# A change to a kernel

A Trainium2 kernel in raw Bass. Each change is traced through the code before it is run; then its result is given, and at the end why.

## The inputs

From the reference program:

~~~python
D_MODEL = 2048
BATCH = 1
SEQ = 512
DEPTH = 1
D_HEAD = 64
N_ATTN_HEADS = D_MODEL // 256
D_VALUE = 2 * D_HEAD
ATTN_WIDTH = N_ATTN_HEADS * D_VALUE
CONV_WIDTH = D_MODEL // 2
CONV_SIZE = 3
Q_BLOCK = 128
ROPE_THETA = 10000.0
NORM_EPS = 1e-5
DEEPNORM_ALPHA = (2.0 * DEPTH) ** 0.25
DEEPNORM_BETA = (8.0 * DEPTH) ** -0.25
SEG_WIDTHS = (ATTN_WIDTH, ATTN_WIDTH, ATTN_WIDTH, ATTN_WIDTH,
              CONV_WIDTH, CONV_WIDTH, CONV_WIDTH, CONV_WIDTH,
              D_MODEL, D_MODEL)
IN_WIDTH = sum(SEG_WIDTHS)
SEG_SPLITS = tuple(int(v) for v in np.cumsum(SEG_WIDTHS)[:-1])
kernel_name = "hybrid_diffattn_shortconv_gated_deepnorm"
_drawn_inputs = setup_inputs
def setup_inputs(seed: int = 0) -> dict:
    key = jax.random.key(seed)
    ks = jax.random.split(key, 20)
    f32 = jnp.float32
    L, D = DEPTH, D_MODEL
    nrm = lambda k, shape: jax.random.normal(k, shape, f32)
    x = nrm(ks[0], (BATCH, SEQ, D))
    c = nrm(ks[1], (BATCH, D))
    positions = jnp.broadcast_to(jnp.arange(SEQ, dtype=jnp.int32), (BATCH, SEQ))
    w_mod = nrm(ks[2], (L, D, 3 * D)) * (0.2 * D ** -0.5)
    b_mod = nrm(ks[3], (L, 3 * D)) * 0.02
    col_scale = jnp.concatenate([
        jnp.full((w,), DEEPNORM_BETA if i in (2, 6) else 1.0, f32)
        for i, w in enumerate(SEG_WIDTHS)])
    w_in = nrm(ks[4], (L, D, IN_WIDTH)) * (D ** -0.5) * col_scale
    lq1 = nrm(ks[5], (L, D_HEAD)) * 0.1
    lk1 = nrm(ks[6], (L, D_HEAD)) * 0.1
    lq2 = nrm(ks[7], (L, D_HEAD)) * 0.1
    lk2 = nrm(ks[8], (L, D_HEAD)) * 0.1
    subln_gain = 1.0 + 0.02 * nrm(ks[9], (L, D_VALUE))
    conv_w = nrm(ks[10], (L, CONV_SIZE, CONV_WIDTH)) * (CONV_SIZE ** -0.5)
    w_proj_a = nrm(ks[11], (L, ATTN_WIDTH, D)) * (DEEPNORM_BETA * ATTN_WIDTH ** -0.5)
    w_proj_b = nrm(ks[12], (L, CONV_WIDTH, D)) * (DEEPNORM_BETA * CONV_WIDTH ** -0.5)
    w_out = nrm(ks[13], (L, D, D)) * (DEEPNORM_BETA * D ** -0.5)
    ln_gain = 1.0 + 0.02 * nrm(ks[14], (L, D))
    ln_bias = 0.02 * nrm(ks[15], (L, D))
    return {"x": x, "c": c, "positions": positions, "w_mod": w_mod, "b_mod": b_mod,
            "w_in": w_in, "lambda_q1": lq1, "lambda_k1": lk1, "lambda_q2": lq2,
            "lambda_k2": lk2, "subln_gain": subln_gain, "conv_w": conv_w,
            "w_proj_a": w_proj_a, "w_proj_b": w_proj_b, "w_out": w_out,
            "ln_gain": ln_gain, "ln_bias": ln_bias}
def setup_inputs(seed=0):
    import zlib
    import numpy as np
    out = dict(_drawn_inputs(seed))
    spreads = {}
    factors = {'b_mod': 8.0,
     'lambda_q1': 200.0,
     'lambda_k1': 8.0,
     'lambda_q2': 8.0,
     'lambda_k2': 8.0,
     'subln_gain': 111.29,
     'conv_w': 4.026,
     'w_proj_a': 3.367,
     'w_proj_b': 4.109,
     'ln_gain': 21.425,
     'ln_bias': 21.331}
    for name, (base, spread) in spreads.items():
        noise = np.random.default_rng([zlib.crc32(name.encode()), seed]).standard_normal(out[name].shape)
        drawn = base * np.exp(spread * noise) if base else spread * noise
        out[name] = __import__('jax').numpy.asarray(drawn.astype(out[name].dtype))
    for name, factor in factors.items():
        out[name] = (out[name] * factor).astype(out[name].dtype)
    return out
~~~

## The kernel

This version passes the check below. Parts that the changes do not touch are left out, as marked.

~~~python
from contextlib import ExitStack
import itertools
import numpy as np
import concourse.bass as bass
from concourse import mybir
F32 = mybir.dt.float32
F32R = mybir.dt.float32r
I32 = mybir.dt.int32
ALU = mybir.AluOpType
ACT = mybir.ActivationFunctionType
AX = mybir.AxisListType
P = 128
D = 2048
T = 512
KT = D // P
HEADS = 8
DH = 64
SEG = 1024
NT = T // P
COLS = 512
# ... lines 21 to 25 left out
RAW_START = 4
BASE = 1
GROUPS = 8
G_COLS = 2 * P
MOD_CHUNKS = 4
MOD_STEPS = 4
SCALE_SLOTS = 8
SHIFT_SLOTS = 4
# ... lines 34 to 38 left out
Y_PARTS = (((0, 1024), (1024, 2048)),) * (NT - 1) + (((0, 1024), (1024, 1664), (1664, 2048)),)
Y_COUNT = tuple(itertools.accumulate(len(parts) for parts in Y_PARTS))
LEAD = 3
SLOTS = 4
# ... lines 43 to 56 left out
FULL, SHORT = 2, 2
LATE_TILES = FULL * 4
S0, S_BLOCK0 = B0 + FULL * MERGE_HALVES, B_BLOCK0 + FULL * MERGE_BLOCKS
# ... lines 60 to 77 stand in the diff
SCORE_AT = {(0, 3): (0, 0), (0, 2): (1, 0), (1, 3): (2, 0), (1, 2): (3, 0),
            (0, 1): (0, 0), (0, 0): (0, 256), (1, 1): (1, 0), (1, 0): (1, 256)}
TURNED_AT = {3: (0, 0), 2: (1, 0), 0: (1, 384), 1: (2, 0)}
PROB_AT = {3: 0, 2: 512, 0: 896, 1: 1024}
# ... lines 82 to 92 left out
def decoder_block(nc, x, xT, cT, positions, w_mod, b_mod, b_cols, w_in, lams, gain, conv_w, w_tail,
                  ln_gain, ln_bias, consts, out):
    ctx = ExitStack()
    with ctx:
        def sb(name, shape, dt=F32, scope=None):
            return (scope or ctx).enter_context(nc.sbuf_tensor(name, shape, dt))
        def sem(name):
            return ctx.enter_context(nc.semaphore(name))
# ... lines 101 to 109 left out
        lam_exp = sb("lam_exp", [P, 2])
        neg_lam = sb("neg_lam", [P, 1])
        row_max = sb("row_max", [P, 8])
        neg_max = sb("neg_max", [P, 8])
        row_sum = sb("row_sum", [P, 8])
# ... lines 115 to 122 stand in the diff
        def stage(name_shapes):
            scope = ExitStack()
            made = [sb(n, s, d, scope) for n, s, d in name_shapes]
            scope.close()
            return made
        a_hi, a_lo, chain = stage([("a_hi", [P, 2, HK, HT], F32R), ("a_lo", [P, 2, HK, HT], F32R),
# ... lines 129 to 132 left out
        gate = sb("gate", [P, D])
# ... lines 134 to 142 left out
        ln_g, s_in = stage([("ln_g", [P, D], F32), ("s_in", [P, HK, HT], F32)])
        _, ln_b = stage([("before_ln_b", [P, D], F32), ("ln_b", [P, D], F32)])
# ... lines 145 to 170 left out
        _, res = stage([("before_res", [P, KT, T], F32), ("res", [P, NT, D], F32)])
        w_end_hi, w_end_lo = stage([("w_end_hi", [P, HK // 2, 2, COLS], F32R), ("w_end_lo", [P, HK // 2, 2, COLS], F32R)])
        gated = cos, sin
        acc = ctx.enter_context(nc.psum_tensor("acc", [P, 4, COLS], F32))
        sc = ctx.enter_context(nc.psum_tensor("sc", [P, 3, 512], F32))
        misc = ctx.enter_context(nc.psum_tensor("misc", [P, 512], F32))
# ... lines 177 to 180 left out
        def scale_in(c):
            at = (c % SCALE_SLOTS) * MOD_STEPS * G_COLS
            return w_mod_in[:, at:at + MOD_STEPS * G_COLS].rearrange("p (k c) -> p k c", k=MOD_STEPS)
        def shift_in(d):
            at = (d % SHIFT_SLOTS) * MOD_STEPS * COLS
            return w_mod_in[:, at:at + MOD_STEPS * COLS].rearrange("p (k c) -> p k c", k=MOD_STEPS)
        def scores(m, t, first, last):
# ... lines 188 to 196 stand in the diff
        def quarter_of(name, tok, c):
            r, q = at[name]
            return res[:, 2 * r + tok, q * MID + c * COLS:q * MID + (c + 1) * COLS]
        def row_of(name, tok):
            r, q = at[name]
            return res[:, 2 * r + tok, q * MID:(q + 1) * MID]
# ... lines 203 to 255 left out
        lo_ready = sem("lo_ready")
        half_done = sem("half_done")
# ... lines 258 to 288 left out
        h_ready = sem("h_ready")
        chain_in = [sem(f"chain_in{n}") for n in range(4)]
        t1_made = sem("t1_made")
# ... lines 292 to 298 stand in the diff
        m_full = sem("m_full")
# ... lines 300 to 313 stand in the diff
        y_ready = sem("y_ready")
        stored = sem("stored")
        SMALL = 5
        block = ctx.enter_context(nc.Block())
        @block.gpsimd
        def _(pool):
# ... lines 320 to 366 left out
            for e in range(SHORT):
                pool.wait_ge(h_ready, LATE_TILES + 4 * e + BASE)
                pool.dma_start(sig_b[:, :, :], g_late[:, 4 * e:4 * e + 4, :]).then_inc(late_back[e], 16)
            def add_weights(m, i, row, col):
                e = added(m, i)
                if e >= 4:
                    pool.wait_ge(added_in[e % 4], 16 * (e // 4))
                k = row * HK + i
                pool.dma_start(chain[:, i], w_tail[k * P:(k + 1) * P, col * MID:(col + 1) * MID].rearrange(
                    "p (a c) -> p a c", a=2), accum_op=ALU.add).then_inc(added_in[e % 4], 16)
            def add_x(name, n):
                r, q = at[name]
                pool.wait_ge(c_gated, 2 * n + 2)
                for tok in range(2):
                    t = 2 * r + tok
                    pool.dma_start(row_of(name, tok), x[t * P:(t + 1) * P, q * MID:(q + 1) * MID], accum_op=ALU.add
                                   ).then_inc(x_added[name], 16)
# ... lines 384 to 398 stand in the diff
                sp.wait_ge(lo_ready, i * (2 * per) + (2 * (u - 1) + RAW_START))
            def head_unit(s, col, raw_slot):
                rows = w_in[s * 4 * P:(s + 1) * 4 * P, :]
                for n, group in enumerate((0, SEG, GATE_B + LATE_TILES * P, 3 * SEG)):
                    sp.dma_start(raw[:, raw_slot, :, n * P:(n + 1) * P],
# ... lines 404 to 541 left out
            sp.wait_ge(half_done, S0 + BASE)
            for n in range(4):
                sp.dma_start(chain[:, 2 * n:2 * n + 2, :, :].rearrange("p k a c -> p k (a c)"),
                             w_tail[2 * n * P:2 * (n + 1) * P, MID:D].rearrange("(k p) c -> p k c", p=P)
                             ).then_inc(chain_in[n], 16)
            def piece(m, i):
# ... lines 548 to 586 stand in the diff
                return act.activation(dst, src, ACT.Copy)
            def round_raw(f, i, per):
                unit = f // 2
                act.wait_ge(raw_landed[unit % 2], i * (16 * per) + 64 * (unit // 2 + 1))
                width = G_TILES * P if f < 2 * GROUPS and f % 2 else COLS
                copy(w_hi[:, f % SLOTS, :, 0:width],
                     raw[:, unit % 2, 2 * (f % 2):2 * (f % 2) + 2, 0:width]).then_inc(hi_ready, 1)
            def round_at(first, i, per, s):
                act.wait_ge(half_done, i * per + (first + s - LEAD + BASE))
                round_raw(first + s, i, per)
            def drain_head(i, z_done):
# ... lines 598 to 607 left out
                act.wait_ge(half_done, z_done)
# ... lines 609 to 627 left out
            def scaled_hi(k):
                act.activation(act_hi[:, k, :], x_in[:, k, :], ACT.Identity,
                               scale=mod[:, KT + k:KT + k + 1]).then_inc(u_ready, 1)
# ... lines 631 to 650 left out
            def drain_gates(block, last):
                dst = gate[:, :].rearrange("p (n t) -> p n t", n=4) if block == 0 else g_out
# ... lines 653 to 661 left out
            def add_shift(p):
                act.wait_ge(shift_ready, p // 2 + 1)
                act.wait_ge(half_done, G2 + p + 1 + BASE)
                for k in (2 * p, 2 * p + 1):
                    for dst in (act_hi, x_in):
                        ins = act.activation(dst[:, k, :], x_in[:, k, :], ACT.Identity,
                                             scale=mod[:, KT + k:KT + k + 1], bias=mod[:, k:k + 1])
# ... lines 669 to 708 left out
            def attend_and_convolve(i, s):
                if s in (2, 4):
# ... lines 711 to 714 left out
                    for m, prob in enumerate((prob0, prob1)):
                        for t in PHASE_TILES[phase]:
                            w = (t + 1) * P
                            e = act.activation(prob[:, PROB_AT[t]:PROB_AT[t] + w], scores(m, t, 0, w),
                                               ACT.Exp, bias=neg_max[:, 4 * m + t:4 * m + t + 1],
                                               scale=DH ** -0.5,
                                               accum_out=row_sum[:, 4 * m + t:4 * m + t + 1])
# ... lines 722 to 782 left out
            for s in range(MERGE_HALVES):
                round_at(A0, 0, 0, s + LEAD)
                if s == 7:
                    for n in range(4):
                        if n < 3:
                            act.wait_ge(bank_full[n], A_BLOCK0 + 1)
                        else:
                            act.wait_ge(half_done, A0 + 8 + BASE)
# ... lines 791 to 802 left out
            def out_hi(m, i):
                f = step_of(m, i)
                if m == S1_T1:
                    act.wait_ge(t1_made, i + 1)
                elif m == S3_T3:
# ... lines 808 to 822 stand in the diff
                copy(place, weights(m, i)).then_inc(hi_ready, 1)
            def hi_part(m, b):
# ... lines 825 to 838 stand in the diff
                    else:
                        act.wait_ge(half_done, step_of(m + 1, 0) + BASE)
# ... lines 841 to 846 stand in the diff
                    round_at(B0, i, MERGE_HALVES, s + LEAD)
                    if s == 7:
                        act.wait_ge(y_split, 2 * HEADS)
                        for n in range(4):
                            act.wait_ge(h_ready, i * 4 + BASE)
                            if n < 3:
                                act.wait_ge(bank_full[n], i * 2 + (B_BLOCK0 + 1))
                            else:
                                act.wait_ge(half_done, i * MERGE_HALVES + (B0 + 8 + BASE))
                            act.activation(sig_b[:, n, :], acc[:, n, :], ACT.Sigmoid
                                           ).then_inc(bank_drained[n], 1)
            for e in range(SHORT):
                for s in range(4):
                    if 4 * e + s + LEAD < 4 * SHORT:
                        round_at(S0, 0, 0, 4 * e + s + LEAD)
                    else:
                        out_hi(A11_B11, 4 * e + s + LEAD - 4 * SHORT)
                    if s == 0:
                        act.wait_ge(late_back[e], 16)
                        for n in range(4):
# ... lines 867 to 914 stand in the diff
            def own(ins):
                ins.then_inc(step, 1)
                count[1] += 1
            def settle(i=0, per=0):
                dve.wait_ge(step, i * per + (count[0] + count[1]))
# ... lines 920 to 923 left out
            def lo_half(first, i, per, s):
# ... lines 925 to 930 left out
                ins.then_inc(lo_ready, 1)
            for events in (qk_ready, ya_done, yb_done, p_ready, h_ready, *bank_drained):
                dve.sem_inc(events, BASE)
            dve.sem_inc(lo_ready, RAW_START)
# ... lines 935 to 940 left out
            def sum_chunk(q, n, rows, width, sums):
                first = 1 if q == DIRECT_GROUP else 0
                for a in range(MOD_STEPS):
                    e = steps_before(q, n) + a
                    dst = mod_sum[:, q % 2, a % sums, 0:width]
                    scale = c_col[:, MOD_STEPS * n + a:MOD_STEPS * n + a + 1]
# ... lines 947 to 1171 left out
            def attend_and_convolve(i, s, settle_hc, base):
                if s % 2 == 1:
                    m = s // 2
                    dst = gate[:, (m % 2) * (D // 2):(m % 2 + 1) * (D // 2)]
# ... lines 1176 to 1292 left out
            def gate_a(first_tile, full, full3, sigmoids=None):
                for n in range(4):
# ... lines 1295 to 1303 left out
                    dve.tensor_tensor(tile, acc[:, n, :], tile, ALU.mult).then_inc(bank_drained[n], 1)
# ... lines 1305 to 1321 left out
            for n in range(4):
                dve.wait_ge(gate_reduced, 1)
                own(dve.tensor_scalar(gate[:, n * 512:(n + 1) * 512], misc[:, :] if n == 3 else sc[:, n, :],
                                      P / ALPHA, None, ALU.mult))
            dve.wait_ge(half_done, B0 + BASE)
            dve.wait_ge(yb_done, HEADS + BASE)
            split_y(yb)
            close(4 + HEADS)
# ... lines 1330 to 1336 stand in the diff
            def make_t1(i):
                dve.wait_ge(chain_in[i // 2], 16)
# ... lines 1339 to 1346 stand in the diff
                ks = slice(4 * b, 4 * b + 4)
                dve.tensor_tensor(a_lo[:, m % 2, ks, :], activations(m, b), a_hi[:, m % 2, ks, :].bitcast(F32),
                                  ALU.subtract).then_inc(a_lo_ready, 1)
            def sums_of_h(m, b):
                ks, late = slice(4 * b, 4 * b + 4), slice(HK + 4 * b, HK + 4 * b + 4)
                if m == S1_T1:
                    dve.wait_ge(h_ready, HK + 4 * b + 4 + BASE)
                    ins = dve.tensor_tensor(s_in[:, ks, :], h[:, ks, HT:T], h[:, late, HT:T], ALU.add)
                if m == S2_T2:
                    dve.wait_ge(a_lo_ready, 2 * S1_T1 + b + 1)
                    ins = dve.tensor_tensor(s_in[:, ks, :], s_in[:, ks, :], h[:, ks, 0:HT], ALU.subtract)
                if m == S4_B22:
# ... lines 1359 to 1365 stand in the diff
                if j < 3:
# ... lines 1367 to 1394 stand in the diff
                for s in range(MERGE_HALVES):
                    lo_half(B0, i, MERGE_HALVES, s + LEAD)
                for n in range(4):
                    if n < 3:
                        dve.wait_ge(bank_full[n], i * 2 + (B_BLOCK0 + 2))
                    else:
                        dve.wait_ge(half_done, i * MERGE_HALVES + (B0 + MERGE_HALVES + BASE))
# ... lines 1402 to 1404 left out
                for n in range(4):
                    dve.wait_ge(bank_drained[n], i * 2 + (B_BLOCK0 + 2 + BASE))
                    tile = h[:, bass.ds(i * 4 + n, 1), :].rearrange("p a t -> p (a t)")
                    dve.tensor_tensor(tile, tile, sig_b[:, n, :], ALU.add).then_inc(h_ready, 1)
            for e in range(SHORT):
# ... lines 1410 to 1417 left out
                for n in range(4):
                    if n < 3:
                        dve.wait_ge(bank_full[n], S_BLOCK0 + e + 1)
                    else:
                        dve.wait_ge(half_done, S0 + 4 * (e + 1) + BASE)
                    dve.wait_ge(sig_ready, SPILLED + 4 * e + n + 1)
                    dve.tensor_tensor(sig_b[:, n, :], acc[:, n, :], sig_b[:, n, :], ALU.mult
                                      ).then_inc(bank_drained[n], 1)
                for n in range(4):
# ... lines 1427 to 1547 stand in the diff
                pe.matmul(dst, a_hi, b_hi, start=first, stop=False, skip_group_check=goes_on)
                pe.matmul(dst, a_hi, b_lo, start=False, stop=False, skip_group_check=goes_on)
                return pe.matmul(dst, a_lo, b_hi, start=False, stop=last, skip_group_check=goes_on)
            def half(first, i, per, s, block0, blocks, at, n_halves, m_hi, m_lo, tokens=False):
                pe.wait_ge(lo_ready, i * per + (first + s + 1 + RAW_START))
                slot = (first + s) % SLOTS
                for n in range(4):
# ... lines 1555 to 1566 left out
                    if n == 3:
                        ins.then_inc(half_done, 1)
                    elif at == n_halves - 1:
                        ins.then_inc(bank_full[n], 1)
            def gate_half(g):
                f = 2 * g + 1
                pe.wait_ge(lo_ready, f + 1 + RAW_START)
# ... lines 1574 to 1658 left out
            def attend(i, s):
# ... lines 1660 to 1675 left out
                if s == 5:
                    pe.wait_ge(p_ready, i + 1 + BASE)
                    for j in range(NT):
                        b, c0 = TURNED_AT[3 - j]
# ... lines 1680 to 1683 left out
                if s == 6:
                    pe.wait_ge(v_split, i + 1)
                    pe.wait_ge(pt_ready, i + 1 + BASE)
                    for j in range(NT - 1):
                        at = slice(PROB_AT[3 - j], PROB_AT[3 - j] + T - j * P)
# ... lines 1689 to 1723 left out
            for n in range(4):
                dst = misc[:, :] if n == 3 else sc[:, n, :]
# ... lines 1726 to 1737 left out
            def out_products(m, i, j, hi, lo, k):
                tok, c = divmod(j, 2)
                cols = slice(tok * P, (tok + 1) * P)
                ins = three(bank(m, j), a_hi[:, m % 2, k, cols], a_lo[:, m % 2, k, cols], hi[:, c, :], lo[:, c, :],
# ... lines 1742 to 1759 stand in the diff
                    if i % 4 == 0:
                        pe.wait_ge(a_lo_ready, 2 * m + i // 4 + 1)
                    for j in range(4):
# ... lines 1763 to 1778 stand in the diff
    from concourse.bass_utils import run_bass_kernel_spmd
    a = np.asarray
    arrays = {
# ... lines 1782 to 1798 left out
    ins, sent = {}, {}
# ... lines 1800 to 1802 left out
        ins[name] = nc.dram_tensor(f"in_{name}", v.shape, mybir.dt.from_np(v.dtype), kind="ExternalInput").ap()
# ... lines 1804 to 1807 left out
~~~

## The check

Each version is built for the chip and then run in the instruction-level simulator with its race detector on. The run must end, and the outputs must be finite and agree with the reference within bounds. A version can fail by a data race, a semaphore race, a deadlock, NaN or inf, wrong values, a read of memory that it has not written, or a refusal by the build. The simulator fills memory that was never written with NaN and refuses most reads of bytes that still belong to an earlier tile.

## Change 1, to the kernel above

~~~diff
--- before.py
+++ after.py
@@ -60,18 +60,26 @@
 BIAS_PIECES = 6
 SHIFT_BEFORE = (G2 + 1, G2 + 4, G2 + 7, V0 + 3)
 O0, O_BLOCK0 = S0 + SHORT * 4, S_BLOCK0 + SHORT
-A11_B11, A12_B21, S1_T1, S2_T2, S4_B22, S3_T3, A22_T4 = range(7)
+A11_B11, S1_T1, S2_T2, S3_T3, A22_T4, A12_B21, S4_B22 = range(7)
 MID = D // 2
 HT = T // 2
 HK = KT // 2
-RING = (A11_B11, A12_B21, S4_B22, S3_T3)
-PIECES = {A11_B11: (0, 0), A12_B21: (1, 0), S4_B22: (1, 1), S3_T3: (0, 0)}
-FRESH = (A11_B11, A12_B21, S1_T1)
-SUMS = (S1_T1, S2_T2, S4_B22, S3_T3)
+RING = (A11_B11, S3_T3, A12_B21, S4_B22)
+PLACES = 8
+PIECES = {A11_B11: (0, 0), S3_T3: (0, 0), A12_B21: (1, 0), S4_B22: (1, 1)}
+FRESH = (A11_B11, S1_T1, A12_B21)
+SUMS = (S1_T1, S2_T2, S3_T3, S4_B22)
+KEPT = (A11_B11, S2_T2, S3_T3, A22_T4)
+GATED = ("C22", "C11", "C12", "C21")
+TILES = (2, 3, 0, 1)
 def step_of(m, i):
     return O0 + HK * m + i
 def piece_of(m, i):
     return HK * RING.index(m) + i
+def place_of(r):
+    return r % PLACES if r < 2 * PLACES else r % SLOTS
+def landings(r):
+    return sum(place_of(n) == place_of(r) for n in range(r + 1))
 def added(m, i):
     return i + (HK if m == A22_T4 else 0)
 PHASE_TILES = ((3, 2), (1, 0))
@@ -115,8 +123,9 @@
         stats = sb("stats", [P, NT, D // COLS, 6])
         mean_var = sb("mean_var", [P, NT, 2])
         rstd = sb("rstd", [P, NT])
-        norm_cols = sb("norm_cols", [P, 4])
-        shifted, ln_eps = norm_cols[:, 0:2], norm_cols[:, 2:3]
+        norm_cols = sb("norm_cols", [P, 13])
+        shifted, ln_eps = norm_cols[:, 0:NT], norm_cols[:, NT:NT + 1]
+        row_total, neg_mean = norm_cols[:, NT + 1:2 * NT + 1], norm_cols[:, 2 * NT + 1:3 * NT + 1]
         raw = sb("raw", [P, 2, 4, COLS])
         w_hi = sb("w_hi", [P, SLOTS, 2, COLS], F32R)
         w_lo = sb("w_lo", [P, SLOTS, 2, COLS], F32R)
@@ -188,9 +197,12 @@
             b, c0 = SCORE_AT[m, t]
             return misc[:, c0 + first:c0 + last] if b == 3 else sc[:, b, c0 + first:c0 + last]
         def ring(r):
-            return raw[:, (r // 2) % 2, 2 * (r % 2):2 * (r % 2) + 2, :]
+            n = place_of(r)
+            if n < SLOTS:
+                return raw[:, n // 2, 2 * (n % 2):2 * (n % 2) + 2, :]
+            return row_of("C22" if n < SLOTS + 2 else "C21", n % 2).rearrange("p (a c) -> p a c", a=2)
         def bank(m, j):
-            if m in (A12_B21, S1_T1, S4_B22):
+            if m in (S1_T1, S4_B22):
                 return misc[:, :] if j == 3 else sc[:, j, :]
             return acc[:, j, :]
         at = {"C11": (0, 0), "C12": (0, 1), "C21": (1, 0), "C22": (1, 1)}
@@ -292,7 +304,7 @@
         t3_made = sem("t3_made")
         t2_turned = sem("t2_turned")
         added_in = [sem(f"added_in{n}") for n in range(4)]
-        piece_in = [sem(f"piece_in{n}") for n in range(SLOTS)]
+        piece_in = [sem(f"piece_in{n}") for n in range(PLACES)]
         s_made = sem("s_made")
         a_hi_ready = sem("a_hi_ready")
         a_lo_ready = sem("a_lo_ready")
@@ -300,14 +312,15 @@
         m_copied = sem("m_copied")
         m_added = sem("m_added")
         c_gated = sem("c_gated")
-        x_added = {name: sem(f"x_added_{name}") for name in ("C11", "C12", "C22")}
-        x21_in = sem("x21_in")
+        x_added = {name: sem(f"x_added_{name}") for name in GATED}
         ln_g_in = sem("ln_g_in")
         ln_b_in = sem("ln_b_in")
+        row_stat = sem("row_stat")
+        joined = sem("joined")
         shift_made = sem("shift_made")
         z_made = sem("z_made")
         scaled = sem("scaled")
-        ln_b_added = [sem(f"ln_b_added{t}") for t in range(2)]
+        ln_b_added = [sem(f"ln_b_added{n}") for n in range(2)]
         step = sem("step")
         var_ready = sem("var_ready")
         std_ready = sem("std_ready")
@@ -384,15 +397,14 @@
             for i in range(HK):
                 pool.wait_ge(lo_ready, step_of(S1_T1, i) + 1 + RAW_START)
                 add_weights(S2_T2, i, 1, 1)
-            add_x("C11", 0)
             for i in range(HK):
                 pool.wait_ge(t2_turned, i + 1)
                 add_weights(A22_T4, i, 1, 0)
-            add_x("C12", 1)
-            add_x("C22", 2)
-            for t in range(2):
-                pool.wait_ge(scaled, 2 * t + 2)
-                pool.dma_start(res[:, t, :], ln_bias.broadcast_to([P, D]), accum_op=ALU.add).then_inc(ln_b_added[t], 16)
+            for n, name in enumerate(GATED):
+                add_x(name, n)
+            for n, t in enumerate(TILES[:2]):
+                pool.wait_ge(scaled, 2 * n + 2)
+                pool.dma_start(res[:, t, :], ln_bias.broadcast_to([P, D]), accum_op=ALU.add).then_inc(ln_b_added[n], 16)
         @block.sync
         def _(sp):
             def wait_raw(i, per, u):
@@ -548,39 +560,41 @@
                 r = piece_of(m, i)
                 if r < SLOTS:
                     sp.wait_ge(lo_ready, O0 - SLOTS + (r - O0) % SLOTS + 1 + RAW_START)
+                elif r < PLACES:
+                    sp.wait_ge(half_done, O0 + BASE)
+                elif m == S3_T3:
+                    sp.wait_ge(t1_made, i + 1)
+                elif m == A12_B21 and i < SLOTS:
+                    sp.wait_ge(lo_ready, step_of(S3_T3, i) + 1 + RAW_START)
                 else:
-                    before = RING[(r - SLOTS) // HK]
-                    if before == A11_B11:
-                        sp.wait_ge(t1_made, (r - SLOTS) % HK + 1)
-                    else:
-                        sp.wait_ge(lo_ready, step_of(before, (r - SLOTS) % HK) + 1 + RAW_START)
+                    before = m if i >= SLOTS else A12_B21
+                    sp.wait_ge(lo_ready, step_of(before, (i - SLOTS) % HK) + 1 + RAW_START)
                 row, col = PIECES[m]
                 k = row * HK + i
                 sp.dma_start(ring(r), w_tail[k * P:(k + 1) * P, col * MID:(col + 1) * MID].rearrange(
-                    "p (a c) -> p a c", a=2)).then_inc(piece_in[r % SLOTS], 16)
+                    "p (a c) -> p a c", a=2)).then_inc(piece_in[place_of(r)], 16)
             for i in range(HK):
                 piece(A11_B11, i)
             sp.wait_ge(h_ready, KT + BASE)
             sp.dma_start(ln_g[:, :], ln_gain.broadcast_to([P, D])).then_inc(ln_g_in, 16)
-            for i in range(HK):
-                piece(A12_B21, i)
-            sp.dma_start(res[:, 2:4, 0:MID], x[HT:T, 0:MID].rearrange("(t p) c -> p t c", p=P)).then_inc(x21_in, 16)
+            for m in (S3_T3, A12_B21):
+                for i in range(HK):
+                    piece(m, i)
             for i in range(HK):
                 piece(S4_B22, i)
-            for i in range(4):
-                piece(S3_T3, i)
-            sp.wait_ge(a_lo_ready, 2 * S4_B22 + 2)
-            sp.dma_start(ln_b[:, :], ln_bias.broadcast_to([P, D])).then_inc(ln_b_in, 16)
-            for i in range(4, HK):
-                piece(S3_T3, i)
-            for t in range(2):
-                sp.wait_ge(ln_b_added[t], 16)
+                if i == 3:
+                    sp.wait_ge(a_lo_ready, 2 * S4_B22 + 2)
+                    sp.dma_start(ln_b[:, :], ln_bias.broadcast_to([P, D])).then_inc(ln_b_in, 16)
+            for n, t in enumerate(TILES[:2]):
+                sp.wait_ge(ln_b_added[n], 16)
                 sp.dma_start(out[t * P:(t + 1) * P, :], res[:, t, :]).then_inc(stored, 16)
-            for t in range(2, NT):
-                for n, (c0, c1) in enumerate(Y_PARTS[t]):
-                    sp.wait_ge(y_ready, Y_COUNT[t] - Y_COUNT[1] - len(Y_PARTS[t]) + n + 1)
+            y_parts = 0
+            for t in TILES[2:]:
+                for c0, c1 in Y_PARTS[t]:
+                    y_parts += 1
+                    sp.wait_ge(y_ready, y_parts)
                     sp.dma_start(out[t * P:(t + 1) * P, c0:c1], res[:, t, c0:c1]).then_inc(stored, 16)
-            sp.wait_ge(stored, 16 * (2 + Y_COUNT[-1] - Y_COUNT[1]))
+            sp.wait_ge(stored, 16 * (2 + y_parts))
         @block.scalar
         def _(act):
             def copy(dst, src):
@@ -808,15 +822,15 @@
                     act.wait_ge(t3_made, i + 1)
                 elif m in PIECES:
                     r = piece_of(m, i)
-                    act.wait_ge(piece_in[r % SLOTS], 16 * (r // SLOTS + 1))
+                    act.wait_ge(piece_in[place_of(r)], 16 * landings(r))
                 else:
                     e = added(m, i)
                     act.wait_ge(added_in[e % 4], 16 * (e // 4 + 1))
                 place = w_hi[:, f % SLOTS]
-                if m == A22_T4 and i < HK // 2:
-                    act.wait_ge(a_lo_ready, 2 * A22_T4 + 2)
+                if m == S4_B22 and i < HK // 2:
+                    act.wait_ge(a_lo_ready, 2 * A12_B21 + 2)
                     place = w_end_hi[:, i]
-                elif m == A22_T4:
+                elif m == S4_B22:
                     act.wait_ge(half_done, f - 2 * SLOTS + 1 + BASE)
                 else:
                     act.wait_ge(half_done, f - LEAD + BASE)
@@ -825,14 +839,13 @@
                 if m == A11_B11:
                     act.wait_ge(half_done, S0 + BASE)
                     act.wait_ge(h_ready, 4 * (b + 1) + BASE)
-                if m == A12_B21:
-                    act.wait_ge(h_ready, HK + 4 * (b + 1) + BASE)
                 if m >= 2:
                     act.wait_ge(half_done, step_of(m - 1, 0) + BASE)
                 if m in SUMS:
                     act.wait_ge(s_made, 2 * SUMS.index(m) + b + 1)
                 copy(a_hi[:, m % 2, 4 * b:4 * b + 4, :], activations(m, b)).then_inc(a_hi_ready, 1)
-            def keep(m, name):
+            def keep(m):
+                name = {A11_B11: "C11", S2_T2: "C12", S3_T3: "C22", A22_T4: "C21"}[m]
                 for j in range(4):
                     if j < 3:
                         act.wait_ge(m_full, 3 * m + j + 1)
@@ -841,6 +854,7 @@
                     copy(quarter_of(name, j // 2, j % 2), bank(m, j)).then_inc(m_copied, 1)
             def turn_t2(i):
                 act.wait_ge(t3_made, i + 1)
+                act.wait_ge(lo_ready, step_of(S2_T2, i) + 1 + RAW_START)
                 act.activation(chain[:, i], chain[:, i], ACT.Copy, scale=-1.0).then_inc(t2_turned, 1)
             with act.Fori(0, FULL) as i:
                 for s in range(MERGE_HALVES):
@@ -867,48 +881,56 @@
                             act.activation(sig_b[:, n, :], sig_b[:, n, :], ACT.Sigmoid).then_inc(sig_ready, 1)
                     elif e == 0 and s < 3:
                         hi_part(A11_B11, s - 1)
-            out_hi(A11_B11, 3)
-            hi_part(A12_B21, 0)
-            out_hi(A11_B11, 4)
-            hi_part(A12_B21, 1)
-            for i in range(5, HK):
+            for i in (3, 4):
                 out_hi(A11_B11, i)
-            for m, name in ((A12_B21, "C11"), (S1_T1, None), (S2_T2, "C22")):
-                for i in range(5):
+            hi_part(S1_T1, 0)
+            out_hi(A11_B11, 5)
+            hi_part(S1_T1, 1)
+            for i in (6, 7):
+                out_hi(A11_B11, i)
+            for m in range(S1_T1, S4_B22):
+                for i in range(HK):
+                    if i == 3 and m - 1 in KEPT:
+                        keep(m - 1)
                     out_hi(m, i)
-                if name:
-                    keep(m - 1, name)
-                hi_part(m + 1, 0)
-                out_hi(m, 5)
-                hi_part(m + 1, 1)
-                for i in (6, 7):
-                    out_hi(m, i)
+                    if m == S3_T3 and i != 2:
+                        turn_t2(i)
+                    if i in (4, 5):
+                        hi_part(m + 1, i - 4)
+                    if m == S3_T3 and i == 3:
+                        turn_t2(2)
+            def moments(t):
+                n = TILES.index(t)
+                if t in (2, 3):
+                    for name in ("C21", "C22"):
+                        act.wait_ge(x_added[name], 32)
+                else:
+                    act.wait_ge(joined, 6)
+                scrap = chain[:, 0:2].rearrange("p k a c -> p (k a c)")
+                act.wait_ge(lo_ready, step_of(A22_T4, 1) + 1 + RAW_START)
+                act.activation(scrap, res[:, t, :], ACT.Copy, accum_out=row_total[:, t:t + 1]).then_inc(row_stat, 1)
+                act.wait_ge(row_stat, 3 * n + 1)
+                act.activation(neg_mean[:, t:t + 1], row_total[:, t:t + 1], ACT.Copy, scale=-1.0 / D
+                               ).then_inc(row_stat, 1)
+                act.wait_ge(row_stat, 3 * n + 2)
+                act.activation(scrap, res[:, t, :], ACT.Square, bias=neg_mean[:, t:t + 1],
+                               accum_out=row_total[:, t:t + 1]).then_inc(row_stat, 1)
+                act.wait_ge(row_stat, 3 * n + 3)
+                act.activation(rstd[:, t:t + 1], row_total[:, t:t + 1], ACT.Sqrt, bias=ln_eps, scale=1.0 / D
+                               ).then_inc(std_ready, 1)
             for i in range(5):
                 out_hi(S4_B22, i)
-            keep(S2_T2, "C12")
-            out_hi(S4_B22, 5)
-            hi_part(S3_T3, 0)
-            out_hi(S4_B22, 6)
-            hi_part(S3_T3, 1)
-            out_hi(S4_B22, 7)
-            for i in range(HK):
-                out_hi(S3_T3, i)
-                turn_t2(i)
-                if i in (4, 5):
-                    hi_part(A22_T4, i - 4)
-            for i in range(HK):
-                out_hi(A22_T4, i)
-            def root(t):
-                act.wait_ge(var_ready, t + 1)
-                act.activation(rstd[:, t:t + 1], mean_var[:, t, 1:2], ACT.Sqrt, bias=ln_eps).then_inc(std_ready, 1)
-            for t in range(2):
-                root(t)
-            for t in range(2):
-                act.wait_ge(shift_made, t + 1)
+            moments(2)
+            for i in range(5, HK):
+                out_hi(S4_B22, i)
+            moments(3)
+            for n, t in enumerate(TILES[:2]):
+                act.wait_ge(shift_made, n + 1)
                 act.activation(res[:, t, :], res[:, t, :], ACT.Identity, scale=rstd[:, t:t + 1],
                                bias=shifted[:, t:t + 1]).then_inc(z_made, 1)
-            for t in range(2, NT):
-                root(t)
+            moments(0)
+            act.wait_ge(var_ready, 1)
+            act.activation(rstd[:, 1:2], mean_var[:, 1, 1:2], ACT.Sqrt, bias=ln_eps).then_inc(std_ready, 1)
         @block.vector
         def _(dve):
             count = [0, 0]
@@ -1330,7 +1352,7 @@
             def out_lo(m, i):
                 f = step_of(m, i)
                 dve.wait_ge(hi_ready, f + 1)
-                end = m == A22_T4 and i < HK // 2
+                end = m == S4_B22 and i < HK // 2
                 dve.tensor_tensor(w_end_lo[:, i] if end else w_lo[:, f % SLOTS], weights(m, i),
                                   (w_end_hi[:, i] if end else w_hi[:, f % SLOTS]).bitcast(F32), ALU.subtract
                                   ).then_inc(lo_ready, 1)
@@ -1339,8 +1361,10 @@
                 dve.tensor_tensor(chain[:, i], ring(piece_of(A11_B11, i)), chain[:, i], ALU.subtract
                                   ).then_inc(t1_made, 1)
             def make_t3(i):
-                at_r = ring(piece_of(S3_T3, i))
-                dve.wait_ge(piece_in[piece_of(S3_T3, i) % SLOTS], 16 * (piece_of(S3_T3, i) // SLOTS + 1))
+                r = piece_of(S3_T3, i)
+                at_r = ring(r)
+                dve.wait_ge(piece_in[place_of(r)], 16 * landings(r))
+                dve.wait_ge(added_in[i % 4], 16 * (i // 4 + 1))
                 dve.tensor_tensor(at_r, at_r, chain[:, i], ALU.subtract).then_inc(t3_made, 1)
             def lo_part(m, b):
                 dve.wait_ge(a_hi_ready, 2 * m + b + 1)
@@ -1359,7 +1383,7 @@
                     dve.wait_ge(a_lo_ready, 2 * S2_T2 + b + 1)
                     ins = dve.tensor_tensor(s_in[:, ks, :], s_in[:, ks, :], h[:, late, 0:HT], ALU.subtract)
                 if m == S3_T3:
-                    dve.wait_ge(half_done, step_of(S4_B22, 0) + BASE)
+                    dve.wait_ge(half_done, step_of(S2_T2, 0) + BASE)
                     ins = dve.tensor_tensor(s3[:, ks, :], h[:, ks, HT:T], h[:, ks, 0:HT], ALU.subtract)
                 ins.then_inc(s_made, 1)
             def wait_full(m, j):
@@ -1367,28 +1391,37 @@
                     dve.wait_ge(m_full, 3 * m + j + 1)
                 else:
                     dve.wait_ge(half_done, step_of(m + 1, 0) + BASE)
-            def join(m, name):
+            def join_c22():
                 for j in range(4):
-                    dst = quarter_of(name, j // 2, j % 2)
-                    wait_full(m, j)
-                    dve.wait_ge(m_copied, {"C11": 0, "C22": 4, "C12": 8}[name] + j + 1)
-                    if name == "C12":
-                        ins = dve.tensor_tensor(dst, dst, bank(m, j), ALU.subtract)
+                    dst = quarter_of("C22", j // 2, j % 2)
+                    dve.wait_ge(m_copied, 4 * KEPT.index(S3_T3) + j + 1)
+                    dve.tensor_tensor(dst, dst, bank(S1_T1, j), ALU.subtract).then_inc(m_added, 1)
+            def times_gate(name):
+                q = at[name][1]
+                kept = {"C11": A11_B11, "C12": S2_T2, "C21": A22_T4}
+                for tok in range(2):
+                    if name == "C22":
+                        dve.wait_ge(m_added, 2 * tok + 2)
                     else:
-                        ins = dve.tensor_tensor(dst, bank(m, j), dst, ALU.add if name == "C11" else ALU.subtract)
-                    ins.then_inc(m_added, 1)
-            def times_gate(name, n):
-                q = at[name][1]
-                for tok in range(2):
-                    dve.wait_ge(m_added, 4 * n + 2 * tok + 2)
+                        dve.wait_ge(m_copied, 4 * KEPT.index(kept[name]) + 2 * tok + 2)
                     dve.tensor_tensor(row_of(name, tok), row_of(name, tok), gate[:, q * MID:(q + 1) * MID], ALU.mult
                                       ).then_inc(c_gated, 1)
-            def stats_of(name):
-                r, q = at[name]
+            def finish(m, js):
+                name, q = ("C11", 0) if m == A12_B21 else ("C12", 1)
                 dve.wait_ge(x_added[name], 32)
-                for tok in range(2):
-                    for c in range(2):
-                        own(dve.bn_stats(stats[:, 2 * r + tok, 2 * q + c, :], quarter_of(name, tok, c)))
+                for j in js:
+                    wait_full(m, j)
+                    c = q * MID + (j % 2) * COLS
+                    own(dve.tensor_tensor(gated[j % 2][:, :], bank(m, j), gate[:, c:c + COLS], ALU.mult))
+                settle()
+                for j in js:
+                    dst = quarter_of(name, j // 2, j % 2)
+                    dve.tensor_tensor(dst, dst, gated[j % 2][:, :], ALU.add if m == A12_B21 else ALU.subtract
+                                      ).then_inc(joined, 1)
+                for j in js:
+                    if j >= 2:
+                        dve.wait_ge(joined, (j if m == A12_B21 else 4 + j) + 1)
+                        own(dve.bn_stats(stats[:, 1, 2 * q + j % 2, :], quarter_of(name, 1, j % 2)))
             def spread(t):
                 dve.bn_aggr(mean_var[:, t, :], stats[:, t, :, :]).then_inc(var_ready, 1)
             with dve.Fori(0, FULL) as i:
@@ -1427,121 +1460,135 @@
                     dve.wait_ge(bank_drained[n], S_BLOCK0 + e + 1 + BASE)
                     tile = h[:, LATE_TILES + 4 * e + n, :]
                     dve.tensor_tensor(tile, tile, sig_b[:, n, :], ALU.add).then_inc(h_ready, 1)
-            for i in range(3, HK):
-                out_lo(A11_B11, i)
-                make_t1(i)
-                if i in (4, 5):
-                    lo_part(A12_B21, i - 4)
+            out_lo(A11_B11, 3)
+            make_t1(3)
+            out_lo(A11_B11, 4)
             for b in range(2):
                 sums_of_h(S1_T1, b)
-            for i in range(5):
-                out_lo(A12_B21, i)
+            out_lo(A11_B11, 5)
+            make_t1(4)
             lo_part(S1_T1, 0)
-            out_lo(A12_B21, 5)
+            out_lo(A11_B11, 6)
+            make_t1(5)
             lo_part(S1_T1, 1)
-            out_lo(A12_B21, 6)
+            out_lo(A11_B11, 7)
+            make_t1(6)
+            out_lo(S1_T1, 0)
+            make_t1(7)
+            for i in (1, 2):
+                out_lo(S1_T1, i)
             for b in range(2):
                 sums_of_h(S2_T2, b)
-            out_lo(A12_B21, 7)
-            for i in range(3):
-                out_lo(S1_T1, i)
-            join(A12_B21, "C11")
             for i in (3, 4):
                 out_lo(S1_T1, i)
             lo_part(S2_T2, 0)
             out_lo(S1_T1, 5)
             lo_part(S2_T2, 1)
             out_lo(S1_T1, 6)
-            for b in range(2):
-                sums_of_h(S4_B22, b)
+            make_t3(0)
             out_lo(S1_T1, 7)
-            for i in range(5):
+            make_t3(1)
+            for i in range(3):
                 out_lo(S2_T2, i)
-            lo_part(S4_B22, 0)
-            out_lo(S2_T2, 5)
-            lo_part(S4_B22, 1)
-            out_lo(S2_T2, 6)
-            times_gate("C11", 0)
-            out_lo(S2_T2, 7)
-            for i in range(5):
-                out_lo(S4_B22, i)
+            make_t3(2)
+            out_lo(S2_T2, 3)
             for b in range(2):
                 sums_of_h(S3_T3, b)
-            out_lo(S4_B22, 5)
+            out_lo(S2_T2, 4)
             lo_part(S3_T3, 0)
-            out_lo(S4_B22, 6)
+            out_lo(S2_T2, 5)
             lo_part(S3_T3, 1)
-            make_t3(0)
-            out_lo(S4_B22, 7)
-            make_t3(1)
-            stats_of("C11")
-            make_t3(2)
+            out_lo(S2_T2, 6)
+            make_t3(3)
+            out_lo(S2_T2, 7)
+            make_t3(4)
             out_lo(S3_T3, 0)
-            make_t3(3)
-            for i in range(1, 4):
+            make_t3(5)
+            for i in (1, 2):
                 out_lo(S3_T3, i)
-                make_t3(3 + i)
-            join(S4_B22, "C12")
+            make_t3(6)
+            out_lo(S3_T3, 3)
             make_t3(7)
             out_lo(S3_T3, 4)
             lo_part(A22_T4, 0)
             out_lo(S3_T3, 5)
             lo_part(A22_T4, 1)
-            times_gate("C12", 1)
+            out_lo(S3_T3, 6)
+            for b in range(2):
+                sums_of_h(S4_B22, b)
+            out_lo(S3_T3, 7)
+            for i in range(4):
+                out_lo(A22_T4, i)
+            join_c22()
+            out_lo(A22_T4, 4)
+            lo_part(A12_B21, 0)
+            out_lo(A22_T4, 5)
+            lo_part(A12_B21, 1)
+            times_gate("C22")
+            out_lo(A22_T4, 6)
+            times_gate("C11")
+            out_lo(A22_T4, 7)
+            out_lo(A12_B21, 0)
+            times_gate("C12")
+            for i in (1, 2, 3):
+                out_lo(A12_B21, i)
+            times_gate("C21")
+            out_lo(A12_B21, 4)
+            lo_part(S4_B22, 0)
+            out_lo(A12_B21, 5)
+            lo_part(S4_B22, 1)
             for i in (6, 7):
-                out_lo(S3_T3, i)
-            def last_quarter(j):
-                t, c = divmod(j, 2)
-                wait_full(A22_T4, j)
-                dst = quarter_of("C21", t, c)
-                own(dve.tensor_tensor(gated[c][:, :], bank(A22_T4, j), gate[:, c * COLS:(c + 1) * COLS], ALU.mult))
+                out_lo(A12_B21, i)
+            for i in range(5):
+                out_lo(S4_B22, i)
+            finish(A12_B21, (0, 1))
+            out_lo(S4_B22, 5)
+            finish(A12_B21, (2, 3))
+            for i in (6, 7):
+                out_lo(S4_B22, i)
+            def shift_of(t):
+                dve.wait_ge(std_ready, TILES.index(t) + 1)
+                own(dve.reciprocal(rstd[:, t:t + 1], rstd[:, t:t + 1]))
                 settle()
-                dve.wait_ge(x21_in, 16)
-                own(dve.tensor_tensor(dst, gated[c][:, :], dst, ALU.add))
-                settle()
-                own(dve.bn_stats(stats[:, 2 + t, c, :], dst))
-            for i in range(7):
-                out_lo(A22_T4, i)
-            join(S3_T3, "C22")
-            out_lo(A22_T4, 7)
-            times_gate("C22", 2)
-            stats_of("C12")
-            settle()
-            for t in range(2):
-                spread(t)
-            last_quarter(0)
-            for t in range(2):
-                dve.wait_ge(std_ready, t + 1)
-                own(dve.reciprocal(rstd[:, t:t + 1], rstd[:, t:t + 1]))
-            settle()
-            for t in range(2):
-                dve.scalar_tensor_tensor(shifted[:, t:t + 1], mean_var[:, t, 0:1], -1.0, rstd[:, t:t + 1],
-                                         ALU.mult, ALU.mult).then_inc(shift_made, 1)
-            stats_of("C22")
-            last_quarter(1)
-            dve.wait_ge(ln_g_in, 16)
-            for t in range(2):
-                dve.wait_ge(z_made, t + 1)
+                if t in TILES[:2]:
+                    dve.tensor_tensor(shifted[:, t:t + 1], neg_mean[:, t:t + 1], rstd[:, t:t + 1], ALU.mult
+                                      ).then_inc(shift_made, 1)
+            def times_gain(t):
+                dve.wait_ge(z_made, TILES.index(t) + 1)
                 for c0 in (0, MID):
                     dve.tensor_tensor(res[:, t, c0:c0 + MID], res[:, t, c0:c0 + MID], ln_g[:, c0:c0 + MID], ALU.mult
                                       ).then_inc(scaled, 1)
-            dve.wait_ge(ln_b_in, 16)
-            for t in (2, 3):
-                if t == 3:
-                    last_quarter(2)
-                    last_quarter(3)
-                settle()
-                spread(t)
+            def centre(t):
                 for c0, c1 in Y_PARTS[t]:
-                    dve.wait_ge(var_ready, t + 1)
-                    own(dve.scalar_tensor_tensor(res[:, t, c0:c1], res[:, t, c0:c1], mean_var[:, t, 0:1],
-                                                 ln_g[:, c0:c1], ALU.subtract, ALU.mult))
-                dve.wait_ge(std_ready, t + 1)
-                own(dve.reciprocal(rstd[:, t:t + 1], rstd[:, t:t + 1]))
-                settle()
+                    if t == 0:
+                        dve.wait_ge(row_stat, 3 * TILES.index(0) + 2)
+                        own(dve.scalar_tensor_tensor(res[:, t, c0:c1], res[:, t, c0:c1], neg_mean[:, t:t + 1],
+                                                     ln_g[:, c0:c1], ALU.add, ALU.mult))
+                    else:
+                        dve.wait_ge(var_ready, 1)
+                        own(dve.scalar_tensor_tensor(res[:, t, c0:c1], res[:, t, c0:c1], mean_var[:, t, 0:1],
+                                                     ln_g[:, c0:c1], ALU.subtract, ALU.mult))
+            def shift(t):
                 for c0, c1 in Y_PARTS[t]:
                     dve.scalar_tensor_tensor(res[:, t, c0:c1], res[:, t, c0:c1], rstd[:, t:t + 1],
                                              ln_b[:, c0:c1], ALU.mult, ALU.add).then_inc(y_ready, 1)
+            dve.wait_ge(ln_g_in, 16)
+            shift_of(2)
+            shift_of(3)
+            times_gain(2)
+            finish(S4_B22, (0, 1))
+            times_gain(3)
+            finish(S4_B22, (2,))
+            centre(0)
+            dve.wait_ge(ln_b_in, 16)
+            shift_of(0)
+            shift(0)
+            finish(S4_B22, (3,))
+            settle()
+            spread(1)
+            centre(1)
+            shift_of(1)
+            shift(1)
         @block.tensor
         def _(pe):
             def three(dst, a_hi, a_lo, b_hi, b_lo, first, last, goes_on=False):
@@ -1742,18 +1789,16 @@
                             i == 0 and m in FRESH, i == HK - 1, m not in FRESH)
                 if i == HK - 1 and j < 3:
                     ins.then_inc(m_full, 1)
-                elif j == 3 and (m < A22_T4 or i == HK - 1):
-                    ins.then_inc(half_done, 1 if m < A22_T4 else HK)
+                elif j == 3 and (m < S4_B22 or i == HK - 1):
+                    ins.then_inc(half_done, 1 if m < S4_B22 else HK)
             def wait_bank(m, j):
                 if m == A11_B11:
                     pe.wait_ge(bank_drained[j], S_BLOCK0 + SHORT + BASE)
-                elif m == S1_T1:
+                elif m == S4_B22:
                     pe.wait_ge(m_added, j + 1)
-                elif m in (S2_T2, S4_B22, S3_T3):
+                elif m != S1_T1:
                     pe.wait_ge(m_copied, 4 * (m - S2_T2) + j + 1)
-                elif m == A22_T4:
-                    pe.wait_ge(m_added, 8 + j + 1)
-            for m in range(A22_T4):
+            for m in range(S4_B22):
                 for i in range(HK):
                     f = step_of(m, i)
                     pe.wait_ge(lo_ready, f + 1 + RAW_START)
@@ -1763,16 +1808,22 @@
                         if i == 0:
                             wait_bank(m, j)
                         out_products(m, i, j, w_hi[:, f % SLOTS], w_lo[:, f % SLOTS], i)
-            pe.wait_ge(a_lo_ready, 2 * A22_T4 + 2)
-            for j in range(4):
-                wait_bank(A22_T4, j)
+            pe.wait_ge(a_lo_ready, 2 * S4_B22 + 2)
+            def end_product(i, j):
+                f = step_of(S4_B22, i)
+                if i == 0:
+                    wait_bank(S4_B22, j)
+                if j == 0:
+                    pe.wait_ge(lo_ready, f + 1 + RAW_START)
+                hi, lo = ((w_end_hi[:, i], w_end_lo[:, i]) if i < HK // 2
+                          else (w_hi[:, f % SLOTS], w_lo[:, f % SLOTS]))
+                out_products(S4_B22, i, j, hi, lo, i)
+            for i in range(HK):
+                for j in range(2):
+                    end_product(i, j)
+            for j in (2, 3):
                 for i in range(HK):
-                    f = step_of(A22_T4, i)
-                    if j == 0:
-                        pe.wait_ge(lo_ready, f + 1 + RAW_START)
-                    hi, lo = ((w_end_hi[:, i], w_end_lo[:, i]) if i < HK // 2
-                              else (w_hi[:, f % SLOTS], w_lo[:, f % SLOTS]))
-                    out_products(A22_T4, i, j, hi, lo, i)
+                    end_product(i, j)
 def kernel(x, c, positions, w_mod, b_mod, w_in, lambda_q1, lambda_k1, lambda_q2, lambda_k2,
            subln_gain, conv_w, w_proj_a, w_proj_b, w_out, ln_gain, ln_bias):
     import concourse.bacc as bacc
~~~

### Trace

1. Hunks in order.
- Constants: products become A11_B11=0, S1_T1=1, S2_T2=2, S3_T3=3, A22_T4=4, A12_B21=5, S4_B22=6. RING, PIECES and SUMS are reordered. PLACES, KEPT, GATED, TILES, `place_of` and `landings` are new.
- `norm_cols` grows from 4 to 13 columns.
- `ring` gains four places in `res` (C22 and C21 rows). `bank` puts A12_B21 in `acc`.
- Semaphores: `piece_in` has 8, plus `x_added`, `row_stat`, `joined`, `ln_b_added`.
- Pool: A22_T4 adds follow `t2_turned`; `add_x` runs over GATED; bias goes on tiles 2 and 3.
- SP: piece waits, `ln_b` load and stores change.
- ACT: `out_hi`, `hi_part`, `keep`, `turn_t2` and the step loop change; `moments` is new.
- DVE: `make_t3`, `sums_of_h`, `join_c22`, `times_gate`, `finish`, the long order and the tail change.
- PE: `wait_bank` and the last product's order change.

2. Ring places. r=0..7 takes 0..7, r=8..15 takes 0..7, and r=16..31 takes 0..3 repeatedly. `landings` gives 1 for r=0, 2 for r=8, 3 for r=16, 4 for r=20, 5 for r=24, 6 for r=28. The ACT wait is `16 * landings(r)`, which matches the DMAs issued on each `piece_in[place_of(r)]`.

3. Is a place refilled too early? S3_T3 piece i waits `t1_made, i + 1`; `make_t1(i)` always comes after `out_lo(A11_B11, i)` on DVE, so both reads precede it. A12_B21 i=0..3 waits for `lo_ready` of S3_T3 i. A12_B21 i=5 waits for A12_B21 i=1. S4_B22 i=0 uses (0-4)%8=4, so A12_B21 i=4, place 0. S4_B22 i=7 waits for S4_B22 i=3. All name the last reader.

4. Places 4..7 lie in `res` rows 2 and 3. The first fill waits `half_done, O0 + BASE`, so every SHORT half has ended on PE; this is stronger than the chain load's S0. Whatever shares those bytes is in left-out lines, but PE's earlier reads are finished. The later overwrite is `keep(S3_T3)`, whose `m_full` wait of 10 needs all eight S3_T3 weights split.

5. PSUM banks. PE at m=2,3,4,5 waits `m_copied` from 4*(m-2)+1, so 1, 5, 9, 13. ACT keeps m=0,2,3,4 during m=1,3,4,5, giving 4, 8, 12, 16 in that order. S4_B22 continues on `sc`/`misc` left by S1_T1 and waits `m_added, j + 1` from `join_c22`. Both line up, and `start` is limited to FRESH products 0, 1, 5.

6. Activation halves. `hi_part(m)` waits for products up to m-2, matching `m % 2`. `s3` now waits only for step_of(S2_T2, 0), when the earlier odd product S1_T1 is done; its declaration is left out. If it shares the odd half, as the old wait (old S2_T2, number 3, finished) would also suit, this fits. `s_made` order S1, S2, S3, S4 matches SUMS.

7. `ln_b` follows `s_in` only after a_lo_ready 14, the last `s_in` read. `w_end_hi` waits a_lo_ready 12, the end of A12_B21's part, the last printed user of `h`. S4_B22 i=4..7 waits half_done for f-8, the A12_B21 step in the same slot.

8. The T2 chain. `add_weights(S2_T2, i)` makes T2 in `chain[:, i]`. `make_t3(i)` now waits `added_in[i % 4]`; i=0 needs 16 and i=7 needs 32 on semaphore 3. `make_t3(0)` can precede `out_lo(S2_T2, 0)`, so does `turn_t2(0)` overwrite T2 before DVE splits it? The new `lo_ready, step_of(S2_T2, i) + 1` wait in `turn_t2` closes that.

9. How does Pool know which chain has been turned? It uses a plain count:
`pool.wait_ge(t2_turned, i + 1)` then `add_weights(A22_T4, i, 1, 0)`.
It needs the turns to occur in index order. ACT's loop for m == S3_T3 reads `if m == S3_T3 and i != 2: turn_t2(i)` and, at the end, `if m == S3_T3 and i == 3: turn_t2(2)`.
- i=0: turn 0, count 1.
- i=1: turn 1, count 2.
- i=2: no turn, count 2.
- i=3: `keep(S2_T2)`, `out_hi(S3_T3, 3)`, then `turn_t2(3)`, count 3; then `turn_t2(2)`, count 4.
- i=4..7: turns 4..7, counts 5..8.
The sequence is 0, 1, 3, 2, 4, 5, 6, 7.

10. Pool at i=2 waits for `t2_turned` 3. The third increment is from `turn_t2(3)`. The accumulate DMA then reads and writes `chain[:, 2]`, while ACT's next instruction, `act.activation(chain[:, i], chain[:, i], ACT.Copy, scale=-1.0)` with i=2, reads and writes those same 1024 columns.

11. Could another wait order the two? For i=2, e = 2+8 = 10, so `add_weights` also waits `added_in[2]` for 16*2 = 32. The S2_T2 adds e=2 and e=6 supply that, not ACT's turn. `turn_t2(2)` waits only `t3_made` 3 and `lo_ready` of S2_T2 step 2, both about earlier work; neither mentions the A22_T4 add. The Pool program has no further wait here. The accumulate reads its destination and writes it later, with nothing holding the bytes in between, as the Trainium skill's DMA page states, so an ACT write in that span is lost.

12. For i=3 Pool waits for 4, after both turns, so only chain 2 is exposed. If the DMA landed first, the sign of the B21 term would flip, a wrong value, but the unordered pair exists on every schedule.

13. Does a hang come first? At m=3, i=3 ACT needs t3_made 4; DVE issues `make_t3(3)` before S3_T3 splits start. `make_t3(6)` precedes `out_lo(S3_T3, 3)`, and its S3 piece waits only on `t1_made` 7. `make_t3(7)` needs the S2_T2 add 7, which waits on S1_T1 splits. No cycle before the turn.

14. The tail. `norm_cols` needs 4+1+4+4 = 13. `joined` 6 covers C11's four quarters and C12's first two, so tile 0 is complete for `moments(0)`. `row_stat` counts 3 per tile in TILES order. `scrap` waits for A22_T4 chain 1 to be split. SP's `y_parts` counts in TILES order like `shift(0)`, `shift(1)`. These agree.

15. Weighing: ring, banks and tail hold on the printed lines. The out-of-order `turn_t2(2)` against an index-ordered count leaves ACT's turn and Pool's accumulate DMA on `chain[:, 2]` unordered, certain on every schedule. The race detector is expected to report a data race; wrong values would only be its consequence.

Verdict before the run: it fails with a data race (chance of passing: 4 in 100).

### Result

The version failed with a data race.

~~~text
RaceCondition: Single-core race (core 0)
READ(chain) without proper synchronization with prior op WRITE(chain) which is Activation instruction #679, but this READ is only synchronized with Activation instructions through #678. The current op is SDMA packets on SWDGE queue 0 (qPoolDynamic) engines 0,1,2,3,4,5,6,7,8,9,10,11,12,13,14,15 (#107 on engine 0).
Prior Instruction I-1801 : ACT Activation wait:S[lo_ready]>=249 out=[dt.float32@chain_set+2048:[[8192, 128], [1, 1024]]] in=[dt.float32@chain_set+2048:[[8192, 128], [1, 1024]], 0, -1, 0] func=ActivationFunctionType.Copy  update:S[t2_turned]++1
Current Instruction I-229 :  PL DMACopy wait:S[added_in2]>=32 out=[dt.float32@chain_set+2048:[[8192, 128], [1, 1024]]] in=[dt.float32@in_w_tail_set+2621440:[[2048, 128], [1, 1024]]] queue=qPoolDynamic mode=Copy oob_is_err=True cce_op=AluOpType.add single_packet=False ant_dge_precooked=False  update:S[added_in2]+=16
~~~

## Trying a fix

Steps 9 to 11 found it: #679 is `turn_t2(2)`, #678 `turn_t2(3)`, and `chain_set+2048` is `chain[:, 2]`. The turns must run in index order. Separately, `centre(0)` waits for `row_stat` 8, although the Square reading `res[:, 0, :]` posts 9; its wait needs 9.

~~~diff
--- before.py
+++ after.py
@@ -894,10 +894,8 @@
                         keep(m - 1)
                     out_hi(m, i)
-                    if m == S3_T3 and i != 2:
+                    if m == S3_T3:
                         turn_t2(i)
                     if i in (4, 5):
                         hi_part(m + 1, i - 4)
-                    if m == S3_T3 and i == 3:
-                        turn_t2(2)
             def moments(t):
                 n = TILES.index(t)
@@ -1562,5 +1560,5 @@
                 for c0, c1 in Y_PARTS[t]:
                     if t == 0:
-                        dve.wait_ge(row_stat, 3 * TILES.index(0) + 2)
+                        dve.wait_ge(row_stat, 3 * TILES.index(0) + 3)
                         own(dve.scalar_tensor_tensor(res[:, t, c0:c1], res[:, t, c0:c1], neg_mean[:, t:t + 1],
                                                      ln_g[:, c0:c1], ALU.add, ALU.mult))
~~~

With turns 0 to 7 in order, count `i + 1` covers turn i before Pool adds to `chain[:, i]`. `turn_t2(2)` needs only `make_t3(2)` and the S2_T2 split 2, both issued earlier on DVE, so no cycle appears. The wait for 9 depends only on ACT's Square, which needs nothing that DVE issues later. Buffers declared in left-out lines, such as `s3`, remain the main risk; a pass is likely. Chance of passing: 85 in 100.

The patched version failed with a data race.

~~~text
RaceCondition: Single-core race (core 0)
WRITE(cos) without proper synchronization with prior op READ(cos) which is DVE instruction #1219, but this WRITE is only synchronized with DVE instructions through #1218.
Prior Instruction I-3756 : DVE TensorTensor wait:S[step]>=257 out=[dt.float32@res_set:[[8192, 128], [1, 512]]] in=[dt.float32@res_set:[[8192, 128], [1, 512]], dt.float32@cos_set:[[512, 128], [1, 512]]] op=AluOpType.add  update:S[joined]++1
Current Instruction I-3762 : DVE TensorTensor wait:S[m_full]>=18 out=[dt.float32@cos_set:[[512, 128], [1, 512]]] in=[dt.float32@acc_set+1024:[[2048, 128], [1, 512]], dt.float32@gate_set:[[2048, 128], [1, 512]]] op=AluOpType.mult  update:S[step]++1
~~~

### A second try, on top of the first

The race on `chain` is gone; another fault that it hid now shows. #1219 (I-3756) is the `joined` add of `finish(A12_B21, (0, 1))` for j=0: it reads `gated[0]`, which is `cos`. I-3762 is the product of `finish(A12_B21, (2, 3))` for j=2, waiting `m_full` 18 = 3*5+2+1, and it writes `cos` again. `settle()` counts only `step`, which the adds do not post, so no wait covers that read; `finish` brought this in. j=3 repeats it on `sin`, and `finish(S4_B22, (2,))` repeats it after j=0 of S4_B22. A repair must wait for the adds before the products: each call waits for all earlier `joined` posts, 2, 4, 6 and 7 for the four later calls. One wait in `finish` serves all of them.

~~~diff
--- before.py
+++ after.py
@@ -1407,4 +1407,7 @@
             def finish(m, js):
                 name, q = ("C11", 0) if m == A12_B21 else ("C12", 1)
+                before = js[0] if m == A12_B21 else 4 + js[0]
+                if before > 0:
+                    dve.wait_ge(joined, before)
                 dve.wait_ge(x_added[name], 32)
                 for j in js:
~~~

The waits for 2, 4, 6 and 7 count only adds that DVE has already issued, so they can neither hang nor miscount, and each product then follows the last read of its `gated` half. `joined` is posted by DVE alone, in order. The other in-place steps of the tail are preceded by `settle()` or by another engine's count. What remains is a fault in buffers that left-out lines declare; a pass is likely. Chance of passing: 84 in 100.

The patched version passed the check.

The pass confirms the turn order and the `joined` waits together. The `row_stat` wait of 9 follows from the code alone: no run reported its race or tested that hunk alone, and the patched version was not run on a chip. The patch cures the faults. It gives up the deferral of turn 2 past `keep(S2_T2)` and the overlap of `centre(0)` with the Square. Index order is needed only because Pool waits for `i + 1`: by the code, a wait for 4 before the add to `chain[:, 2]` would also cover turn 2 in the order 0, 1, 3, 2. Of the `joined` waits, those for 4 and 7 repeat waits that the call before has already made for its `bn_stats`. No further place to mend shows in the printed lines.

## Why change 1 failed

A wait on a plain count proves a particular event only when that event must be among the increments counted or be earlier work that one of them covers; Pool's wait for `i + 1` on `t2_turned` takes turn `i` to be among the first `i + 1`. Before the change ACT's loop called `turn_t2(i)` for each i in turn. A buffer that a compute instruction reads may be rewritten by a later one only after a wait or an explicit drain that covers its last read, on the same engine too where the later one does not itself read the buffer: the old `last_quarter` posted its adds to `step`, which `settle()` counts. A chip would be exposed to the first fault too: ACT's write can be lost, or the added piece negated. No run shows what a chip does with the second.

The trace in hindsight. Steps 9 to 11 decided the first fault: the turn order, the third increment, and no other wait covering turn 2. The first run confirms them.

The counts that step 14 lists agree, but step 15's claim that the tail holds is false. The trace passes over `finish`, whose calls for `(2, 3)` of A12_B21 and `(2,)` of S4_B22 write `gated` again with no wait on the earlier reads; the first try's run reported the first of these. It also leaves out `centre(0)`, which waited only for the `neg_mean` write while the Square in `moments(0)` could still read `res[:, 0, :]`.

Step 3's "always" rests on left-out lines for A11_B11 i=0..2. Steps 4, 6 and 7 lean on unseen declarations or on `activations`. Step 4 names only `keep(S3_T3)` as the later overwrite; that holds for places 4 and 5, while places 6 and 7 lie in C21, which `keep(A22_T4)` overwrites later still.

To carry over. When a consumer waits on a plain count as if it were an index, list the producer's increments in issue order after any reordering. When a buffer is overwritten, in place or on reuse, check that a wait covers its last reader, on the same engine as well as on another, not just the value needed.
